# A change to a kernel

A Trainium2 kernel in raw Bass. Each change is traced through the code before it is run; then its result is given, and at the end why.

## The inputs

From the reference program:

~~~python
D_MODEL = 1024
BATCH = 1
SEQ = 256
DEPTH = 2
N_HEADS = 8
QK_NOPE_DIM = 128
QK_ROPE_DIM = 64
QK_DIM = QK_NOPE_DIM + QK_ROPE_DIM
V_HEAD_DIM = 128
Q_LORA_RANK = 384
KV_LORA_RANK = 256
ROPE_THETA = 10000.0
Q_BLOCK = 128
POOL_WINDOWS = (2, 4, 8, 16)
N_POOL_GROUPS = 4
POOL_GROUP_DIM = 128
POOL_DIM = N_POOL_GROUPS * POOL_GROUP_DIM
N_BRANCHES = 2
IN_DIM = POOL_DIM + Q_LORA_RANK + KV_LORA_RANK + QK_ROPE_DIM + N_BRANCHES * D_MODEL
SPLIT_POINTS = (POOL_DIM,
                POOL_DIM + Q_LORA_RANK,
                POOL_DIM + Q_LORA_RANK + KV_LORA_RANK,
                POOL_DIM + Q_LORA_RANK + KV_LORA_RANK + QK_ROPE_DIM)
D_FF = 2816
NORM_EPS = 1e-6
kernel_name = "macaron_gated_pool_mla_trunk"
_drawn_inputs = setup_inputs
def setup_inputs(seed: int = 0) -> dict:
    key = jax.random.key(seed)
    ks = jax.random.split(key, 24)
    f32 = jnp.float32
    def w(k, shape, fan_in):
        return jax.random.normal(k, shape, f32) * (fan_in ** -0.5)
    def gain(k, shape):
        return 1.0 + 0.02 * jax.random.normal(k, shape, f32)
    L, D = DEPTH, D_MODEL
    offsets = jax.random.randint(ks[1], (BATCH, 1), 0, 4096, dtype=jnp.int32)
    positions = offsets + jnp.arange(SEQ, dtype=jnp.int32)[None, :]
    return {
        "x": jax.random.normal(ks[0], (BATCH, SEQ, D), f32),
        "positions": positions,
        "norm_ffn1": gain(ks[2], (L, D)),
        "ffn1_up": w(ks[3], (L, D, 2 * D_FF), D),
        "ffn1_down": w(ks[4], (L, D_FF, D), D_FF),
        "norm_mix": gain(ks[5], (L, D)),
        "w_in": w(ks[6], (L, D, IN_DIM), D),
        "b_gate": 0.02 * jax.random.normal(ks[7], (L, N_BRANCHES * D), f32),
        "pool_maps": w(ks[8], (L, N_POOL_GROUPS, POOL_GROUP_DIM, POOL_GROUP_DIM), POOL_GROUP_DIM),
        "pool_scale": 1.0 + 0.1 * jax.random.normal(ks[9], (L, POOL_DIM), f32),
        "w_pool_proj": w(ks[10], (L, POOL_DIM, D), POOL_DIM),
        "q_latent_norm": gain(ks[11], (L, Q_LORA_RANK)),
        "w_uq": w(ks[12], (L, Q_LORA_RANK, N_HEADS * QK_DIM), Q_LORA_RANK),
        "kv_latent_norm": gain(ks[13], (L, KV_LORA_RANK)),
        "w_ukv": w(ks[14], (L, KV_LORA_RANK, N_HEADS * (QK_NOPE_DIM + V_HEAD_DIM)), KV_LORA_RANK),
        "w_attn_proj": w(ks[15], (L, N_HEADS * V_HEAD_DIM, D), N_HEADS * V_HEAD_DIM),
        "w_out": w(ks[16], (L, D, D), D),
        "norm_ffn2": gain(ks[17], (L, D)),
        "ffn2_up": w(ks[18], (L, D, 2 * D_FF), D),
        "ffn2_down": w(ks[19], (L, D_FF, D), D_FF),
        "final_norm": gain(ks[20], (D,)),
    }
def setup_inputs(seed=0):
    import zlib
    import numpy as np
    out = dict(_drawn_inputs(seed))
    spreads = {}
    factors = {'norm_ffn1': 4.667,
     'norm_mix': 4.07,
     'b_gate': 8.0,
     'q_latent_norm': 8.0,
     'kv_latent_norm': 8.0,
     'norm_ffn2': 5.67,
     'final_norm': 2.956}
    for name, (base, spread) in spreads.items():
        noise = np.random.default_rng([zlib.crc32(name.encode()), seed]).standard_normal(out[name].shape)
        drawn = base * np.exp(spread * noise) if base else spread * noise
        out[name] = __import__('jax').numpy.asarray(drawn.astype(out[name].dtype))
    for name, factor in factors.items():
        out[name] = (out[name] * factor).astype(out[name].dtype)
    return out
~~~

## The kernel

This version passes the check below. Parts that the changes do not touch are left out, as marked.

~~~python
import numpy as np
from contextlib import ExitStack
import concourse.bass as bass
from concourse import mybir
F32 = mybir.dt.float32
F32R = mybir.dt.float32r
I32 = mybir.dt.int32
ACT = mybir.ActivationFunctionType
ALU = mybir.AluOpType
AX = mybir.AxisListType
P = 128
S, D, DEPTH = 256, 1024, 2
TB = S // P
# ... lines 14 to 18 left out
PG = len(WINDOWS)
RAMP = max(WINDOWS)
POOL = PG * P
FF = 2816
# ... lines 23 to 29 left out
CH = 256
NCH = FF // CH
KCH = CH // P
GROUP = 2048
WARM, KEEP = 4, 3
RING = 3
N512 = 512
# ... lines 37 to 39 left out
QW = 2 * QK
FFN_GROUPS = 3 * NCH
M_Q, M_KV, M_POOL, M_G0, M_G1, M_G2, M_MAPS, M_G3 = 0, 2, 4, 6, 8, 10, 12, 13
M_PAIR = 15
# ... lines 44 to 46 left out
MIX_GROUPS = M_WO + 4
MIX0 = FFN_GROUPS
FFN2_0 = FFN_GROUPS + MIX_GROUPS
GROUPS = 2 * FFN_GROUPS + MIX_GROUPS
UPS = (NCH, 1, NCH - 1)
SEVEN = NCH - 2
A11, A21, A12, A22, S1, S3, S2, S4 = range(8)
B11, B12, B21, B22 = range(4)
T1, T3, T2, T4 = range(4)
PLAIN, SUMS = 0, 1
FIRST = ((A11, PLAIN, B11, 4), (A12, PLAIN, B21, 0))
# ... lines 58 to 63 stand in the diff
TWO_PI = (6.28125, float(np.float32(0.0019350051879882812)), 3.0199159819344e-07)
PI_LOW = float(np.nextafter(np.float32(np.pi), np.float32(0)))
# ... lines 66 to 73 left out
GU_BANK, TR_BANK = 4, 6
# ... lines 75 to 77 left out
def shape_constants():
    causal = np.where(np.arange(P)[:, None] >= np.arange(P)[None, :], 0.0, MASKED).astype(np.float32)
    t = np.arange(S)
    window = np.zeros((S, PG, S), np.float32)
# ... lines 82 to 87 left out
    window = np.concatenate([window[:P].reshape(P, -1), window[P:, :, P:].reshape(P, -1)], axis=1)
# ... lines 89 to 99 left out
    def __init__(self, sem, per_layer, first=0):
        self.sem, self.per_layer, self.first = sem, per_layer, first
    def upto(self, layer, n):
        return layer * self.per_layer + (n + self.first)
def trunk(nc, x_in, positions, gains, ffn1_up, ffn1_down, w_in, b_gate, pool_maps, pool_scale,
          w_pool_proj, q_latent_norm, w_uq, kv_latent_norm, w_ukv, w_attn_proj, w_out,
          ffn2_up, ffn2_down, c_causal, c_window, c_inv_count, c_rotary, out):
    with ExitStack() as ctx:
# ... lines 108 to 111 left out
        def event(name, per_layer, first=0):
            return Event(sem(name), per_layer, first)
        x = sb("x", [P, TB, D])
        xs = sb("xs", [P, TB, D])
        raw = sb("raw", [P, RING, GROUP])
        w_hi = sb("w_hi", [P, RING, GROUP], F32R)
        w_lo = sb("w_lo", [P, RING, GROUP], F32R)
        xT = sb("xT", [P, 2, KD, S], F32R)
        pair1 = sb("pair1", [P, 2, KD, S], F32R)
        small_T = sb("small_T", [P, 2, 4 * S], F32R)
# ... lines 122 to 124 left out
        window = sb("window", [P, PG * (S + P)], F32R)
        gates = sb("gates", [P, TB, 2 * D])
        scores = sb("scores", [P, 2, 3 * S])
# ... lines 128 to 132 left out
        hid_sums = sb("hid_sums", [P, 2, S])[:, :, :]
# ... lines 134 to 137 left out
        psum = ctx.enter_context(nc.psum_tensor("psum", [P, 8, N512], F32))
        silu_sb = scores[:, 0, 0:TB * CH].rearrange("p (t n) -> p t n", t=TB)
        act_sb = scores[:, 1, 0:TB * CH].rearrange("p (t n) -> p t n", t=TB)
        tmp = scores[:, :, :].rearrange("p a n -> p (a n)")[:, 0:PG * S]
        poolT = oT[:, :, 0:PG, :]
        tsum = xs[:, :, :].rearrange("p a n -> p (a n)")
# ... lines 144 to 149 stand in the diff
        kvlat_s = xs[:, 1, 0:TB * 3 * P].rearrange("p (t n) -> p t n", t=TB)
        rot_a = xs[:, 1, 3 * S:3 * S + TB * ROPE].rearrange("p (t n) -> p t n", t=TB)
# ... lines 152 to 174 left out
        raw_landed = [sem(f"raw_landed{i}") for i in range(RING)]
# ... lines 176 to 185 left out
        const_landed, out_landed = sem("const_landed"), sem("out_landed")
        gain_landed, latg_landed, bias_landed = sem("gain_landed"), sem("latg_landed"), sem("bias_landed")
        w_hi_done = event("w_hi_done", GROUPS)
        w_lo_done = event("w_lo_done", GROUPS, RING)
        w_used = event("w_used", GROUPS, RING)
# ... lines 191 to 202 left out
        ms_done = event("ms_done", 3 * TB)
        rstd_done = event("rstd_done", 3 * TB)
# ... lines 205 to 215 stand in the diff
        sumB_step = event("sumB_step", 2 * 3 * SEVEN)
        sumB_hi, sumB_lo = event("sumB_hi", 2 * 2 * SEVEN), event("sumB_lo", 2 * 2 * SEVEN)
        m1_copied, joined = event("m1_copied", 2), event("joined", 2 * 8)
# ... lines 219 to 264 left out
        def y_ready(eng, L, s, h, t):
            n = TB * h + t
            if s != 2:
                g = FFN_GROUPS if s == 1 else GROUPS
                if n == 3:
                    eng.wait_ge(w_used.sem, w_used.upto(L, g))
# ... lines 271 to 274 left out
            else:
                eng.wait_ge(w_used.sem, w_used.upto(L, MIX0 + M_WO + 2 * h + 2))
        def tr_view(bank):
            return psum[:, bank, :].rearrange("p (k n) -> p k n", k=4)
        def hid_cols(j):
            return slice(KCH * S, 2 * KCH * S) if j == NCH - 1 else slice(0, KCH * S)
        def gu_bank(j, t):
            if not isinstance(j, int) or 2 <= j < NCH - 1:
                return WORK_BANK
            return {0: (4, 5), 1: (WORK_BANK, 7), NCH - 1: (WORK_BANK, 4)}[j][t]
        def tr_bank(j):
# ... lines 286 to 293 stand in the diff
            return f * FFN2_0 + (1 if isinstance(j, int) and j == 0 else 3 * j)
        def rope_rows(p):
# ... lines 296 to 345 left out
        def _(sp):
            def load(L, q, r, src, dst=None):
# ... lines 348 to 350 left out
                sp.wait_ge(w_lo_done.sem, w_lo_done.upto(L, RING * q + r + 1 - RING))
                sp.sem_inc(loads_begun, 1)
                sp.dma_start(dst, src).then_inc(raw_landed[r], 16)
            def load_up(L, f, q, r, j, a, room=None):
                src = ups[f][L, a * 4 * P:(a + 1) * 4 * P, :].rearrange("(k p) (u n) -> p k u n", p=P, u=2)
                dst = (raw[:, r, :] if room is None else room).rearrange("p (k u n) -> p k u n", k=4, u=2)
                load(L, q, r, src[:, :, 0, bass.ds(j * CH, CH)], dst[:, :, 0, :])
                sp.dma_start(dst[:, :, 1, :], src[:, :, 1, bass.ds(j * CH, CH)]).then_inc(raw_landed[r], 16)
            def load_seven(L, f, q, j):
                sp.wait_ge(sumB_step.sem, sumB_step.upto(L, (f * SEVEN + j - 1) * 3 + 3))
# ... lines 361 to 366 stand in the diff
                src = ups[0][0, a * 4 * P:(a + 1) * 4 * P, :].rearrange("(k p) (u n) -> p k u n", p=P, u=2)
                dst = raw[:, a, :].rearrange("p (k u n) -> p k u n", k=4, u=2)
                for k in range(4):
                    sp.dma_start(dst[:, k], src[:, k, :, 0:CH]).then_inc(first_landed[a][k], 16)
                    if (a, k) == (0, 1):
                        sp.dma_start(x[:, 1, half(0)], x_in[0, blk(1), half(0)]).then_inc(x_landed[0][1], 16)
            def ffn(L, f):
                q0 = f * FFN2_0 // RING
                if L == 0 and f == 0:
                    load_first(0)
                    for t in range(TB):
                        sp.dma_start(x[:, t, half(1)], x_in[0, blk(t), half(1)]).then_inc(x_landed[1][t], 16)
                    load_first(1)
                else:
                    load_up(L, f, q0, 0, 0, 0)
                    load_up(L, f, q0, 1, 0, 1)
# ... lines 383 to 393 stand in the diff
                    load(L, (MIX0 + m) // RING, m % RING, mix_source(m, L))
                ffn(L, 1)
            for t, h in ((0, 0), (0, 1), (1, 1)):
                sp.wait_ge(out_rows[h], t + 1)
                sp.dma_start(out_v[:, t, half(h)], xs[:, t, half(h)]).then_inc(out_landed, 16)
            sp.wait_ge(out_landed, 16 * TB * 2)
        @block.gpsimd
        def _(pool):
            def broadcast(dst, src, landed):
                return pool.dma_start(dst, src.to_broadcast(list(dst.shape))).then_inc(landed, 16)
# ... lines 404 to 409 left out
            def load_tables():
                pool.wait_ge(act_done.sem, act_done.upto(0, 4 * TB))
                pool.dma_start(freq, c_rotary).then_inc(pos_landed, 16)
                for i in range(4):
                    pool.dma_start(pos_f_i[i * HALF:(i + 1) * HALF, :],
                                   positions[0:1, i * QUAD:(i + 1) * QUAD].to_broadcast([HALF, QUAD])).then_inc(pos_landed, 16)
# ... lines 416 to 422 stand in the diff
            def rsqrt(dst, src, width, done):
                return pool.tensor_tensor(dst, src, half_neg[:, 0:width], ALU.pow).then_inc(done, 1)
# ... lines 425 to 429 left out
            def rot_op(ins):
# ... lines 431 to 433 left out
                if step[0] % STEPS_EACH == 0:
                    pool.wait_ge(act_done.sem, act_done.upto(0, 4 * TB + step[0] // STEPS_EACH))
# ... lines 436 to 442 left out
            def rotary_angles():
# ... lines 444 to 446 left out
                tensor(angle[:, 0:QUAD], pos_f, freq[:, 0:QUAD], ALU.mult)
# ... lines 448 to 454 stand in the diff
                        scalar(product, turns, -c * unit, ALU.mult)
# ... lines 456 to 480 left out
            def next_gain(L, s):
# ... lines 482 to 484 left out
                broadcast(gain[:, :], gains[bass.ds(L * 3 + s + 1, 1), :], gain_landed)
# ... lines 486 to 491 stand in the diff
                broadcast(lat_gain[:, 0:QR], q_latent_norm[bass.ds(L, 1), :], latg_landed)
                broadcast(lat_gain[:, QR:QR + KVR], kv_latent_norm[bass.ds(L, 1), :], latg_landed)
# ... lines 494 to 527 left out
        def _(act):
            def split(L, q, r, m=None, twos=0, room=None):
                per_layer = GROUPS // RING + 2 * UPS[r]
                act.wait_ge(raw_landed[r], (L * per_layer + q + 1 + twos - (2 if r < 2 else 0)) * 16)
                act.wait_ge(w_used.sem, w_used.upto(L, RING * q + r + 1 - RING))
# ... lines 533 to 538 stand in the diff
                act.activation(w_hi[:, 1, piece], raw[:, 1, piece],
                               ACT.Copy).then_inc(first_hi if k < 3 else w_hi_done.sem, 1)
            def first_norm(h, t):
# ... lines 542 to 545 left out
                act.activation(xT[:, 0, 4 * h:4 * h + 4, blk(t)], first_x(h, t), ACT.Copy).then_inc(norm_hi.sem, 1)
# ... lines 547 to 553 left out
            def begin():
                act.sem_inc(w_hi_done.sem, 1)
# ... lines 556 to 571 left out
                for i in range(2):
                    cols = slice(i * GROUP // 2, (i + 1) * GROUP // 2)
# ... lines 574 to 581 left out
            def high(L, after, n, dst, src, done):
                act.wait_ge(after.sem, after.upto(L, n))
                act.activation(dst, src, ACT.Copy).then_inc(done.sem, 1)
# ... lines 585 to 599 left out
            def silu(L, f, j):
                if isinstance(j, int) and j == 0:
                    act.wait_ge(rstd_done.sem, rstd_done.upto(L, 2 * TB * f + TB))
                for t in range(TB):
                    silu_rows(L, f, j, t)
            def silu_rows(L, f, j, t):
                products(act, L, gu_done, f * NCH + j, t, gu_group(f, j))
# ... lines 607 to 627 stand in the diff
                cols = slice(2 * i * N512, 2 * (i + 1) * N512)
                act.wait_ge(sumB_step.sem, sumB_step.upto(L, (f * SEVEN + d) * 3 + (1, 3)[i]))
                act.activation(tsum_hi[:, cols], tsum[:, cols], ACT.Copy).then_inc(sumB_hi.sem, 1)
                if i:
                    act.sem_inc(w_hi_done.sem, 1)
            def sumB(L, f, d):
                for i in range(2):
                    sumB_half(L, f, d, i)
            def ffn(L, f):
                q0 = f * FFN2_0 // RING
                u0, u2 = f * UPS[0], f * UPS[2]
                if f == 0 and L == 0:
# ... lines 640 to 642 left out
                    silu_rows(0, 0, 0, 1)
                else:
                    silu(L, f, 0)
# ... lines 646 to 674 stand in the diff
                    split_mix(L, 0)
                elif L < DEPTH - 1:
                    split(L + 1, 0, 0, None, 1)
                hidden(L, f, j)
            def operands(L, p, which):
                for part in which:
# ... lines 681 to 690 left out
                    act.activation(flat(pair(p, part), 0), src, ACT.Copy).then_inc(part_hi.sem, 1)
# ... lines 692 to 867 left out
        def _(dve):
# ... lines 869 to 872 left out
            def minus(dst, a, b):
                return dve.tensor_tensor(dst, a, b, ALU.subtract)
            def split(L, q, r, m=None, room=None):
                dve.wait_ge(w_hi_done.sem, w_hi_done.upto(L, RING * q + r + 1))
                for dst, src in split_pieces(m):
                    last = minus(dst(w_lo[:, r, :]), src(raw[:, r, :] if room is None else room),
                                 dst(w_hi[:, r, :].bitcast(F32)))
                last.then_inc(w_lo_done.sem, 1)
# ... lines 881 to 885 left out
            def low(L, high_done, n, dst, src, hi, done):
                dve.wait_ge(high_done.sem, high_done.upto(L, n))
                minus(dst, src, hi.bitcast(F32)).then_inc(done.sem, 1)
# ... lines 889 to 979 left out
            def begin():
# ... lines 981 to 1000 left out
                for i in range(2):
# ... lines 1002 to 1005 left out
                    cols = slice(i * GROUP // 2, (i + 1) * GROUP // 2)
# ... lines 1007 to 1049 left out
            def hidden_product(L, f, j):
                for t in range(TB):
                    hidden_rows(L, f, j, t)
            def hidden_rows(L, f, j, t):
                n = (f * NCH + j) * TB + t + 1
# ... lines 1055 to 1060 stand in the diff
            def half_split(L, q, r, i):
                if i == 0:
                    dve.wait_ge(w_hi_done.sem, w_hi_done.upto(L, RING * q + r + 1))
                cols = slice(i * GROUP // 2, (i + 1) * GROUP // 2)
# ... lines 1065 to 1078 stand in the diff
                dve.wait_ge(sumA_step.sem, sumA_step.upto(L, n + 1))
# ... lines 1080 to 1085 stand in the diff
            def plainB(L, f, d):
                dve.wait_ge(plainB_hi.sem, plainB_hi.upto(L, f * SEVEN + d + 1))
                minus(quad(w_lo[:, 1, :], B11), quad(raw[:, 1, :], B11), quad(w_hi[:, 1, :], B11).bitcast(F32))
                rest = slice(B21 * N512, GROUP)
                minus(w_lo[:, 1, rest], raw[:, 1, rest], w_hi[:, 1, rest].bitcast(F32)).then_inc(plainB_lo.sem, 1)
            def addB_first(L, f, d):
                dve.wait_ge(raw_landed[1], (L * (GROUPS // RING + 2 * UPS[1]) + f * FFN2_0 // RING + d + (f + 1) * UPS[1]) * 16)
                if not (isinstance(d, int) and d == 0):
                    dve.wait_ge(sumB_lo.sem, sumB_lo.upto(L, (f * SEVEN + d) * 2))
                b = raw[:, 1, :].rearrange("p (k c n) -> p k c n", k=2, c=2)
                minus(tsum[:, 0:2 * N512].rearrange("p (c n) -> p c n", c=2), b[:, :, 1, :],
                      b[:, 0, :, :]).then_inc(sumB_step.sem, 1)
            def addB_second(L, f, d):
                n = (f * SEVEN + d) * 3
                dve.wait_ge(sumB_step.sem, sumB_step.upto(L, n + 1))
                minus(quad(tsum, T2), quad(raw[:, 1, :], B22), quad(tsum, T1)).then_inc(sumB_step.sem, 1)
                dve.wait_ge(sumB_step.sem, sumB_step.upto(L, n + 2))
                minus(quad(tsum, T4), quad(raw[:, 1, :], B21), quad(tsum, T2)).then_inc(sumB_step.sem, 1)
            def addB(L, f, d):
                addB_first(L, f, d)
                addB_second(L, f, d)
            def sumB_half(L, f, d, i):
# ... lines 1108 to 1119 stand in the diff
                mul_add(x[:, t, half(h)], src, 0.5, x[:, t, half(h)]).then_inc(joined.sem, 1)
            def join_first(L, f):
                dve.wait_ge(w_used.sem, w_used.upto(L, RING * (f * FFN2_0 // RING + SEVEN) + 2))
                dve.wait_ge(m1_copied.sem, m1_copied.upto(L, f + 1))
                into_x(L, f, 1, 0, 0, m1, 0)
                dve.tensor_tensor(u2, psum[:, 6, :], m1, ALU.add).then_inc(joined.sem, 1)
                dve.wait_ge(joined.sem, joined.upto(L, 8 * f + 2))
                dve.tensor_tensor(u3, psum[:, 7, :], u2, ALU.add).then_inc(joined.sem, 1)
# ... lines 1128 to 1133 left out
            def ffn(L, f):
                q0 = f * FFN2_0 // RING
                hidden_product(L, f, 0)
                if f == 0 and L == 0:
                    split(0, 1, 0, None, early_room)
                    addB_first(L, f, 0)
                else:
                    addB_first(L, f, 0)
# ... lines 1142 to 1172 stand in the diff
                hidden(L, f, j)
                if f == 0:
# ... lines 1175 to 1177 left out
            def gate(L, c):
                for t in range(TB):
                    g = gates[:, t, c * N512:(c + 1) * N512]
                    dve.wait_ge(bias_landed, (L + 1) * 16 * TB)
# ... lines 1182 to 1412 left out
        def _(pe):
# ... lines 1414 to 1417 left out
            def wait(ev, L, n):
                pe.wait_ge(ev.sem, ev.upto(L, n))
            def weights(L, q, r):
                wait(w_lo_done, L, RING * q + r + 1)
                return w_hi[:, r, :], w_lo[:, r, :]
# ... lines 1423 to 1439 left out
            def project(w, width, bank, a, stat_T, halves, done=None, before=None, piece=None):
                hi, lo = w
                for t in range(TB):
                    if before is not None:
                        before(t)
                    for k in range(4):
                        if piece is not None and t == 0:
                            piece(k)
                        cols = slice(k * width, (k + 1) * width)
# ... lines 1449 to 1471 left out
            def whole_products(bank):
# ... lines 1473 to 1488 left out
                nc.tensor.sem_inc(w_used.sem, 1)
            def turn_hidden(L, f, j):
                wait(act_done, L, (f * NCH + j) * TB + TB)
                for t in range(TB):
                    for k in range(KCH):
                        last = nc.tensor.transpose(psum[:, tr_bank(j), k * S + t * P:k * S + (t + 1) * P],
                                                   act_sb[:, t, k * P:(k + 1) * P], ident[:, :])
                last.then_inc(hid_tr.sem, 1)
            def down(L, f, q, r, j, between=None):
                hi, lo = weights(L, q, r)
                at = hid_cols(j).start
                final = j == NCH - 1
# ... lines 1501 to 1507 stand in the diff
                    if i and between is not None:
                        between(i)
                    for k in range(KCH):
                        cols = slice(k * D + n * N512, k * D + (n + 1) * N512)
# ... lines 1512 to 1517 left out
                last.then_inc(w_used.sem, 1)
            def seven(d, which):
                for a, kind, b, bank in which:
                    hi, lo = ((w_hi[:, 1, :], w_lo[:, 1, :]), (tsum_hi, tsum_lo))[kind]
                    tile = slice(a * P, (a + 1) * P)
                    last = passes(psum[:, bank, :], small_T[:, 0, tile], small_T[:, 1, tile], quad(hi, b), quad(lo, b),
                                  first=(isinstance(d, int) and d == 0),
                                  last=(isinstance(d, int) and d == SEVEN - 1 and bank >= 4))
                return last
# ... lines 1527 to 1534 stand in the diff
                    if t:
                        last.then_inc(w_used.sem, 1)
                if t == 0:
                    last.then_inc(gu_done.sem, 1)
            def ffn(L, f):
                q0 = f * FFN2_0 // RING
                gu = (GU_BANK, GU_BANK + 1)
                if f == 0 and L == 0:
                    whole_products(gu)
                    def next_piece(k):
                        if k < 3:
                            pe.wait_ge(first_lo, k + 1)
                        else:
                            wait(w_lo_done, 0, 2)
# ... lines 1549 to 1554 left out
                def next_half(k):
                    if k == 0:
                        pe.wait_ge(next_half_lo, 1)
                    elif k == 2:
                        wait(w_lo_done, 0, 3)
                def second_chunk():
                    banks = (gu_bank(1, 0), gu_bank(1, 1))
                    if f == 0 and L == 0:
                        project((w_hi[:, 2, :], w_lo[:, 2, :]), N512, banks, 0, xT, 2, piece=next_half)
                    else:
# ... lines 1565 to 1598 stand in the diff
                    wait(joined, L, 8 * f + 2)
                    down(L, f, q0 + j, 1, j - 1, turn_last)
                def turn_last(i):
                    if i == 2:
                        turn_hidden(L, f, NCH - 1)
                def turn_next(i):
# ... lines 1605 to 1611 stand in the diff
                if f and L == DEPTH - 1:
                    down(L, f, q0 + NCH - 1, 2, NCH - 1)
# ... lines 1614 to 1621 left out
            def pair_queries(L, p):
                hi, lo = mix_weights(L, M_PAIR + 2 * p)
                for part, tile0, count in ((QN, 0, 2), (QRO, 2, 1)):
                    free(L, p, part)
                    for i in range(count):
                        for k in range(3):
                            cols = slice(k * QW + (tile0 + i) * P, k * QW + (tile0 + i + 1) * P)
# ... lines 1629 to 1633 left out
            def pair_keys(L, p):
                hi, lo = mix_weights(L, M_PAIR + 2 * p + 1)
                free(L, p, KN)
                for i in range(2):
                    for k in range(2):
                        cols = slice(k * N512 + i * 2 * P, k * N512 + i * 2 * P + P)
# ... lines 1640 to 1713 left out
            def pool_mix(L):
                hi, lo = mix_weights(L, M_MAPS)
# ... lines 1716 to 1829 left out
~~~

## The check

Each version is built for the chip and then run in the instruction-level simulator with its race detector on. The run must end, and the outputs must be finite and agree with the reference within bounds. A version can fail by a data race, a semaphore race, a deadlock, NaN or inf, wrong values, a read of memory that it has not written, or a refusal by the build. The simulator fills memory that was never written with NaN and refuses most reads of bytes that still belong to an earlier tile. The race detector takes semaphore waits and drains, with what follows from them, as order. Queue order serves between TensorE's matmuls and transposes, except in the row-tile case below; on another engine it does not order a compute instruction's write after an earlier compute instruction's read, whatever the distance. It also counts as data races, when nothing orders them, two engines on one PSUM bank and 32-partition quadrant, reads included; two matmuls from different row tiles of one tiling mode into one bank and quadrant; and two Pool instructions in which different Q7 cores both read or both write the same 16 partitions, the cores being counted from each operand's start partition. A wait on an engine's compute instruction covers its earlier compute instructions. Most reads of SBUF or PSUM bytes last written under another tensor's name are refused, padding included.

## Change 1, to the kernel above

~~~diff
--- before.py
+++ after.py
@@ -58,6 +58,9 @@
 SECOND = ((S4, PLAIN, B22, 1), (S1, SUMS, T1, 5), (S3, SUMS, T3, 7))
 THIRD = ((S2, SUMS, T2, 6), (A22, SUMS, T4, 2))
 WORK_BANK = 3
+BLOCK = 32
+BLOCKS = P // BLOCK
+MOVED = 16 * BLOCKS
 assert GROUPS % RING == 0 and FFN2_0 % RING == 0 and FFN_GROUPS % RING == 0
 QUARTER_TURN = float(np.float32(np.pi / 2))
 ROUND = 1.5 * 2.0 ** 23
@@ -144,6 +147,7 @@
         tsum_hi, tsum_lo = (oT[:, i, :, :].rearrange("p a n -> p (a n)") for i in range(2))
         m1, u2, u3 = (tsum[:, i * N512:(i + 1) * N512] for i in range(3))
         hidT = scores[:, :, 2 * S:3 * S]
+        hid_rows = [hidT[:, t, :].rearrange("p (i k c) -> p k i c", i=4, k=KCH) for t in range(TB)]
         mixT = xp[:, :, :].rearrange("p s (g t) -> p s g t", g=PG)
         xpt = xp[:, :, :].rearrange("p s (t n) -> p s t n", t=TB)
         qlat_s = xs[:, 0, 0:TB * QR].rearrange("p (t n) -> p t n", t=TB)
@@ -205,11 +209,17 @@
         gu_done = event("gu_done", 2 * NCH)
         silu_done = event("silu_done", 2 * NCH * TB)
         act_done = event("act_done", 2 * NCH * TB)
-        hid_tr = event("hid_tr", 2 * NCH)
+        hid_tr = event("hid_tr", 2 * 2)
         hid_hi = event("hid_hi", 2)
         hid_lo = event("hid_lo", 2)
-        hid_copied = event("hid_copied", 2 * (SEVEN + 1))
-        plainA_hi, plainA_lo = event("plainA_hi", 2 * (SEVEN + 1)), event("plainA_lo", 2 * (SEVEN + 1))
+        hid_copied = event("hid_copied", 2)
+        hid_turned = [event(f"hid_turned{t}", 2 * SEVEN) for t in range(TB)]
+        hid_stored = [event(f"hid_stored{t}", 2 * SEVEN * 16) for t in range(TB)]
+        hid_moved = [event(f"hid_moved{t}", 2 * SEVEN * MOVED) for t in range(TB)]
+        hid_blocks = nc.dram_tensor("hid_blocks", (TB, BLOCKS, BLOCKS, BLOCK, KCH * BLOCK), F32, kind="Internal").ap()
+        half_hi, half_lo = event("half_hi", 2 * 2 * (SEVEN - 1)), event("half_lo", 2 * SEVEN)
+        plain_used = event("plain_used", 2 * SEVEN)
+        plainA_hi, plainA_lo = event("plainA_hi", 2 * (SEVEN + 1) * TB), event("plainA_lo", 2 * (SEVEN + 1) * TB)
         sumA_step = event("sumA_step", 2 * 3 * SEVEN)
         sumA_hi, sumA_lo = event("sumA_hi", 2 * SEVEN), event("sumA_lo", 2 * SEVEN)
         plainB_hi, plainB_lo = event("plainB_hi", 2 * SEVEN), event("plainB_lo", 2 * SEVEN)
@@ -286,8 +296,17 @@
             return TR_BANK if isinstance(j, int) and j in (0, NCH - 1) else WORK_BANK
         def quad(v, i):
             return v[:, i * N512:(i + 1) * N512]
-        def hid_tile(v, i):
-            return v[:, i % 4 // 2, i % 2 * P:(i % 2 + 1) * P]
+        def hid_sum(i):
+            i -= S1
+            return hid_sums[:, i // 2, i % 2 * P:(i % 2 + 1) * P].rearrange("p (i c) -> p i c", i=4)
+        def tile_rows(v, t):
+            return v.rearrange("p (k t i c) -> p t k i c", k=KCH, t=TB, i=4)[:, t]
+        def moved_count(f, d):
+            return (f * SEVEN + d) * MOVED
+        def plain_count(f, d, t):
+            return (f * (SEVEN + 1) + d) * TB + t + 1
+        def half_count(f, j, r):
+            return (f * (SEVEN - 1) + j - 2) * 2 + (1 if r else 2)
         def two(v):
             return v.rearrange("p (a n) -> p a n", a=2)
         def gu_group(f, j):
@@ -361,6 +380,15 @@
                 sp.sem_inc(loads_begun, 1)
                 sp.dma_start(raw[:, 1, :].rearrange("p (k n) -> p k n", k=KCH),
                              downs[f][L, bass.ds(j * CH, CH), :].rearrange("(k p) n -> p k n", p=P)).then_inc(raw_landed[1], 16)
+            def store_hidden(L, f, j, t):
+                sp.wait_ge(hid_turned[t].sem, hid_turned[t].upto(L, f * SEVEN + j))
+                sp.dma_start(hid_blocks[t].rearrange("m i r e -> (i r) m e"),
+                             silu_sb[:, t, :].rearrange("p (m e) -> p m e", m=BLOCKS)).then_inc(hid_stored[t].sem, 16)
+            def fetch_hidden(L, f, j, t):
+                sp.wait_ge(hid_stored[t].sem, hid_stored[t].upto(L, (f * SEVEN + j) * 16))
+                for m in range(BLOCKS):
+                    dst = hidT[m * BLOCK:(m + 1) * BLOCK, t, :].rearrange("r (i e) -> r i e", i=BLOCKS)
+                    sp.dma_start(dst, hid_blocks[t, m].rearrange("i r e -> r i e")).then_inc(hid_moved[t].sem, 16)
             def load_down(L, f, q, r, j):
                 load(L, q, r, downs[f][L, bass.ds(j * CH, CH), :].rearrange("(k p) n -> p k n", p=P))
             def load_first(a):
@@ -383,11 +411,22 @@
                 load_up(L, f, q0, 2, 1, 0)
                 load_up(L, f, q0 + 1, 0, 1, 1, early_room if L == 0 and f == 0 else None)
                 load_down(L, f, q0 + 1, 1, 0)
-                with nc.sync.Fori(2, NCH) as j:
+                load_up(L, f, q0 + 1, 2, 2, 0)
+                load_up(L, f, q0 + 2, 0, 2, 1)
+                load_seven(L, f, q0 + 2, 1)
+                store_hidden(L, f, 1, 0)
+                fetch_hidden(L, f, 1, 0)
+                store_hidden(L, f, 1, 1)
+                with nc.sync.Fori(3, NCH) as j:
                     load_up(L, f, q0 + j - 1, 2, j, 0)
+                    fetch_hidden(L, f, j - 2, 1)
                     load_up(L, f, q0 + j, 0, j, 1)
+                    store_hidden(L, f, j - 1, 0)
                     load_seven(L, f, q0 + j, j - 1)
+                    fetch_hidden(L, f, j - 1, 0)
+                    store_hidden(L, f, j - 1, 1)
                 load_down(L, f, q0 + NCH - 1, 2, NCH - 1)
+                fetch_hidden(L, f, SEVEN, 1)
             for L in range(DEPTH):
                 ffn(L, 0)
                 for m in range(MIX_GROUPS):
@@ -416,7 +455,6 @@
                 with nc.allow_non_contiguous_dma(reason="256 positions"):
                     pool.dma_start(pos_col_i[:, :], positions.rearrange("b (t p) -> p (b t)", p=P)).then_inc(pos_landed, 16)
                 pool.dma_start(causal[:, P:], c_causal).then_inc(const_landed, 16)
-                pool.dma_start(window[:, :], c_window.bitcast(F32R)).then_inc(const_landed, 16)
                 broadcast(inv_count[:, :], c_inv_count, const_landed)
                 with nc.allow_non_contiguous_dma(reason="1024 scales"):
                     pool.dma_start(pscale[:, :, :], pool_scale.rearrange("l (g p) -> p l g", p=P)).then_inc(const_landed, 16)
@@ -448,7 +486,10 @@
                 for t in range(TB):
                     cols = slice(QUAD + t * HALF, QUAD + (t + 1) * HALF)
                     tensor(angle[:, cols], freq[:, cols], pos_col[:, t:t + 1].to_broadcast([P, HALF]), ALU.mult)
+                pool.dma_start(window[:, :], c_window.bitcast(F32R)).then_inc(const_landed, 16)
                 for unit in (1024.0, 1.0):
+                    if unit == 1.0:
+                        broadcast(gates[:, 1, :], b_gate[0:1, :], bias_landed)
                     scalar(turns, angle, 1.0 / (2 * np.pi * unit), ALU.mult, ROUND, ALU.add)
                     scalar(turns, turns, -ROUND, ALU.add)
                     for c in TWO_PI:
@@ -486,6 +527,8 @@
             pool.wait_ge(exponent_set, 1)
             def rest(L):
                 for t in range(TB):
+                    if L == 0 and t:
+                        continue
                     pool.wait_ge(plainB_hi.sem, plainB_hi.upto(L, SEVEN - TB + t))
                     broadcast(gates[:, t, :], b_gate[bass.ds(L, 1), :], bias_landed)
                 pool.wait_ge(plainB_hi.sem, plainB_hi.upto(L, SEVEN))
@@ -533,6 +576,14 @@
                 for dst, src in split_pieces(m):
                     last = act.activation(dst(w_hi[:, r, :]), src(raw[:, r, :] if room is None else room), ACT.Copy)
                 last.then_inc(w_hi_done.sem, 1)
+            def half_split(L, f, q, r, j, twos):
+                per_layer = GROUPS // RING + 2 * UPS[r]
+                act.wait_ge(raw_landed[r], (L * per_layer + q + 1 + twos - (2 if r < 2 else 0)) * 16)
+                act.wait_ge(w_used.sem, w_used.upto(L, RING * q + r + 1 - RING))
+                for i in range(2):
+                    cols = slice(i * GROUP // 2, (i + 1) * GROUP // 2)
+                    act.activation(w_hi[:, r, cols], raw[:, r, cols],
+                                   ACT.Copy).then_inc(w_hi_done.sem if i else half_hi.sem, 1)
             def first_split(k):
                 act.wait_ge(first_landed[1][k], 16)
                 piece = slice(k * N512, (k + 1) * N512)
@@ -607,21 +658,33 @@
                 act.activation(silu_sb[:, t, :], psum[:, gu_bank(j, t), 0:CH], ACT.Silu,
                                scale=rstd(t)).then_inc(silu_done.sem, 1)
             def hidden(L, f, j):
-                high(L, hid_tr, f * NCH + j + 1, small_T[:, 0, hid_cols(j)], psum[:, TR_BANK, :], hid_hi)
-            def copy_hidden(L, f, j):
-                if not (isinstance(j, int) and j == 0):
-                    act.wait_ge(plainA_lo.sem, plainA_lo.upto(L, f * (SEVEN + 1) + j))
-                high(L, hid_tr, f * NCH + j + 1, hidT, two(psum[:, tr_bank(j), :]), hid_copied)
-            def plainA(L, f, d):
-                if not (isinstance(d, int) and d == 0):
-                    act.wait_ge(w_used.sem, w_used.upto(L, RING * (f * FFN2_0 // RING + d) + 2))
-                high(L, hid_copied, f * (SEVEN + 1) + d + 1, two(small_T[:, 0, 0:N512]), hidT, plainA_hi)
+                high(L, hid_tr, 2 * f + 2, small_T[:, 0, hid_cols(j)], psum[:, TR_BANK, :], hid_hi)
+            def copy_hidden(L, f):
+                act.wait_ge(hid_tr.sem, hid_tr.upto(L, 2 * f + 1))
+                for t in range(TB):
+                    last = act.activation(hid_rows[t], tile_rows(psum[:, tr_bank(0), :], t), ACT.Copy)
+                last.then_inc(hid_copied.sem, 1)
+            def sums_free(L, f, d):
+                act.wait_ge(w_used.sem, w_used.upto(L, RING * (f * FFN2_0 // RING + d) + 2))
+            def plainA(L, f, d, t):
+                if isinstance(d, int) and d == 0:
+                    act.wait_ge(hid_copied.sem, hid_copied.upto(L, f + 1))
+                else:
+                    if t == 0:
+                        act.wait_ge(plain_used.sem, plain_used.upto(L, f * SEVEN + d))
+                    else:
+                        sums_free(L, f, d)
+                    act.wait_ge(hid_moved[t].sem, hid_moved[t].upto(L, moved_count(f, d)))
+                act.activation(tile_rows(small_T[:, 0, 0:N512], t), hid_rows[t], ACT.Copy).then_inc(plainA_hi.sem, 1)
             def sumA(L, f, d):
                 high(L, sumA_step, (f * SEVEN + d) * 3 + 3, two(small_T[:, 0, N512:2 * N512]), hid_sums, sumA_hi)
             def plainB(L, f, d):
                 q = f * FFN2_0 // RING + d + 1
                 act.wait_ge(raw_landed[1], (L * (GROUPS // RING + 2 * UPS[1]) + q - 1 + (f + 1) * UPS[1]) * 16)
-                act.wait_ge(w_used.sem, w_used.upto(L, RING * q + 2 - RING))
+                if isinstance(d, int) and d == 0:
+                    act.wait_ge(w_used.sem, w_used.upto(L, RING * q + 2 - RING))
+                else:
+                    act.wait_ge(plain_used.sem, plain_used.upto(L, f * SEVEN + d))
                 act.activation(quad(w_hi[:, 1, :], B11), quad(raw[:, 1, :], B11), ACT.Copy)
                 act.activation(w_hi[:, 1, B21 * N512:], raw[:, 1, B21 * N512:], ACT.Copy).then_inc(plainB_hi.sem, 1)
             def sumB_half(L, f, d, i):
@@ -646,29 +709,32 @@
                     split(L, q0 + 1, 0, None, u0 + 2)
                 plainB(L, f, 0)
                 sumB_half(L, f, 0, 0)
-                copy_hidden(L, f, 0)
-                plainA(L, f, 0)
+                copy_hidden(L, f)
+                plainA(L, f, 0, 0)
+                plainA(L, f, 0, 1)
                 sumA(L, f, 0)
                 split(L, q0 + 1, 2, None, u2 + 2)
                 sumB_half(L, f, 0, 1)
                 silu(L, f, 1)
                 split(L, q0 + 2, 0, None, u0 + 3)
-                copy_hidden(L, f, 1)
                 with nc.scalar.Fori(2, NCH - 1) as j:
-                    plainA(L, f, j - 1)
+                    plainA(L, f, j - 1, 0)
                     plainB(L, f, j - 1)
+                    silu_rows(L, f, j, 0)
+                    sums_free(L, f, j - 1)
+                    sumB_half(L, f, j - 1, 0)
+                    sumB_half(L, f, j - 1, 1)
+                    plainA(L, f, j - 1, 1)
                     sumA(L, f, j - 1)
-                    silu_rows(L, f, j, 0)
-                    sumB(L, f, j - 1)
-                    split(L, q0 + j, 2, None, u2 + j + 1)
+                    half_split(L, f, q0 + j, 2, j, u2 + j + 1)
                     silu_rows(L, f, j, 1)
-                    split(L, q0 + j + 1, 0, None, u0 + j + 2)
-                    copy_hidden(L, f, j)
+                    half_split(L, f, q0 + j + 1, 0, j, u0 + j + 2)
                 j = NCH - 1
-                plainA(L, f, SEVEN)
-                high(L, plainA_hi, f * (SEVEN + 1) + SEVEN + 1, m1, psum[:, 4, :], m1_copied)
+                plainA(L, f, SEVEN, 0)
+                high(L, plainA_hi, plain_count(f, SEVEN, 0), m1, psum[:, 4, :], m1_copied)
                 split(L, q0 + j, 1, None, (f + 1) * UPS[1])
                 silu_rows(L, f, j, 0)
+                plainA(L, f, SEVEN, 1)
                 split(L, q0 + j, 2, None, u2 + UPS[2])
                 silu_rows(L, f, j, 1)
                 if f == 0:
@@ -1055,6 +1121,10 @@
                 dve.wait_ge(silu_done.sem, silu_done.upto(L, n))
                 dve.scalar_tensor_tensor(out=act_sb[:, t, :], in0=psum[:, gu_bank(j, t), CH:2 * CH], scalar=rstd(t),
                                          in1=silu_sb[:, t, :], op0=ALU.mult, op1=ALU.mult).then_inc(act_done.sem, 1)
+            def turn_blocks(L, f, j, t):
+                dve.wait_ge(act_done.sem, act_done.upto(L, (f * NCH + j) * TB + t + 1))
+                dve.transpose(silu_sb[:, t, :].rearrange("p (m k c) -> p m k c", m=BLOCKS, k=KCH),
+                              act_sb[:, t, :].rearrange("p (k m c) -> p m k c", m=BLOCKS, k=KCH)).then_inc(hid_turned[t].sem, 1)
             def hidden(L, f, j):
                 low(L, hid_hi, f + 1, small_T[:, 1, hid_cols(j)], psum[:, TR_BANK, :],
                     small_T[:, 0, hid_cols(j)], hid_lo)
@@ -1065,14 +1135,33 @@
                 last = minus(w_lo[:, r, cols], raw[:, r, cols], w_hi[:, r, cols].bitcast(F32))
                 if i:
                     last.then_inc(w_lo_done.sem, 1)
-            def plainA(L, f, d):
-                low(L, plainA_hi, f * (SEVEN + 1) + d + 1, two(small_T[:, 1, 0:N512]), hidT,
-                    two(small_T[:, 0, 0:N512]), plainA_lo)
+            def up_halves(L, f, q, r, j):
+                if j is None:
+                    dve.wait_ge(w_hi_done.sem, w_hi_done.upto(L, RING * q + r + 1))
+                for i in range(2):
+                    if j is not None:
+                        if i:
+                            dve.wait_ge(w_hi_done.sem, w_hi_done.upto(L, RING * q + r + 1))
+                        else:
+                            dve.wait_ge(half_hi.sem, half_hi.upto(L, half_count(f, j, r)))
+                    cols = slice(i * GROUP // 2, (i + 1) * GROUP // 2)
+                    last = minus(w_lo[:, r, cols], raw[:, r, cols], w_hi[:, r, cols].bitcast(F32))
+                    if i:
+                        last.then_inc(w_lo_done.sem, 1)
+                    elif r == 0:
+                        last.then_inc(half_lo.sem, 1)
+            def plainA(L, f, d, t):
+                dve.wait_ge(plainA_hi.sem, plainA_hi.upto(L, plain_count(f, d, t)))
+                minus(tile_rows(small_T[:, 1, 0:N512], t), hid_rows[t],
+                      tile_rows(small_T[:, 0, 0:N512], t).bitcast(F32)).then_inc(plainA_lo.sem, 1)
             def addA(L, f, d):
                 n = (f * SEVEN + d) * 3
-                tile = lambda i: hid_tile(hidT if i < 4 else hid_sums, i)
-                dve.wait_ge(hid_copied.sem, hid_copied.upto(L, f * (SEVEN + 1) + d + 1))
-                if not (isinstance(d, int) and d == 0):
+                tile = lambda i: hid_rows[i % 2][:, i // 2] if i < S1 else hid_sum(i)
+                if isinstance(d, int) and d == 0:
+                    dve.wait_ge(hid_copied.sem, hid_copied.upto(L, f + 1))
+                else:
+                    for t in range(TB):
+                        dve.wait_ge(hid_moved[t].sem, hid_moved[t].upto(L, moved_count(f, d)))
                     dve.wait_ge(sumA_lo.sem, sumA_lo.upto(L, f * SEVEN + d))
                 dve.tensor_tensor(tile(S1), tile(A21), tile(A22), ALU.add)
                 minus(tile(S3), tile(A11), tile(A21)).then_inc(sumA_step.sem, 1)
@@ -1080,6 +1169,7 @@
                 minus(tile(S2), tile(S1), tile(A11)).then_inc(sumA_step.sem, 1)
                 dve.wait_ge(sumA_step.sem, sumA_step.upto(L, n + 2))
                 minus(tile(S4), tile(A12), tile(S2)).then_inc(sumA_step.sem, 1)
+                dve.sem_inc(w_lo_done.sem, 1)
             def sumA(L, f, d):
                 low(L, sumA_hi, f * SEVEN + d + 1, two(small_T[:, 1, N512:2 * N512]), hid_sums,
                     two(small_T[:, 0, N512:2 * N512]), sumA_lo)
@@ -1108,12 +1198,6 @@
                 cols = slice(2 * i * N512, 2 * (i + 1) * N512)
                 dve.wait_ge(sumB_hi.sem, sumB_hi.upto(L, (f * SEVEN + d) * 2 + i + 1))
                 minus(tsum_lo[:, cols], tsum[:, cols], tsum_hi[:, cols].bitcast(F32)).then_inc(sumB_lo.sem, 1)
-                if i:
-                    dve.wait_ge(sumB_lo.sem, sumB_lo.upto(L, (f * SEVEN + d) * 2 + 2))
-                    dve.sem_inc(w_lo_done.sem, 1)
-            def sumB(L, f, d):
-                for i in range(2):
-                    sumB_half(L, f, d, i)
             def into_x(L, f, n, t, h, src, after):
                 if after:
                     dve.wait_ge(joined.sem, joined.upto(L, 8 * f + after))
@@ -1142,31 +1226,47 @@
                     split(L, q0 + 1, 0)
                 plainB(L, f, 0)
                 addA(L, f, 0)
-                plainA(L, f, 0)
+                plainA(L, f, 0, 0)
+                plainA(L, f, 0, 1)
                 sumA(L, f, 0)
                 addB_second(L, f, 0)
                 sumB_half(L, f, 0, 0)
-                hidden_product(L, f, 1)
+                hidden_rows(L, f, 1, 0)
+                turn_blocks(L, f, 1, 0)
+                hidden_rows(L, f, 1, 1)
+                turn_blocks(L, f, 1, 1)
                 sumB_half(L, f, 0, 1)
                 split(L, q0 + 1, 2)
-                split(L, q0 + 2, 0)
-                with nc.vector.Fori(2, NCH - 1) as j:
+                def body(j):
+                    up_halves(L, f, q0 + j, 0, None if isinstance(j, int) and j == 2 else j - 1)
+                    if not (isinstance(j, int) and j == 2):
+                        sumB_half(L, f, j - 2, 1)
+                    plainA(L, f, j - 1, 0)
+                    plainB(L, f, j - 1)
+                    addB_first(L, f, j - 1)
+                    hidden_rows(L, f, j, 0)
+                    turn_blocks(L, f, j, 0)
+                    addB_second(L, f, j - 1)
                     addA(L, f, j - 1)
-                    plainA(L, f, j - 1)
-                    plainB(L, f, j - 1)
+                    plainA(L, f, j - 1, 1)
                     sumA(L, f, j - 1)
-                    hidden_rows(L, f, j, 0)
-                    addB(L, f, j - 1)
-                    sumB(L, f, j - 1)
-                    half_split(L, q0 + j, 2, 0)
+                    sumB_half(L, f, j - 1, 0)
+                    if isinstance(j, int) and j == SEVEN:
+                        sumB_half(L, f, j - 1, 1)
+                    up_halves(L, f, q0 + j, 2, j)
                     hidden_rows(L, f, j, 1)
-                    half_split(L, q0 + j, 2, 1)
-                    split(L, q0 + j + 1, 0)
+                    turn_blocks(L, f, j, 1)
+                body(2)
+                with nc.vector.Fori(3, SEVEN) as j:
+                    body(j)
+                body(SEVEN)
                 j = NCH - 1
-                plainA(L, f, SEVEN)
+                up_halves(L, f, q0 + j, 0, j - 1)
+                plainA(L, f, SEVEN, 0)
                 join_first(L, f)
                 hidden_rows(L, f, j, 0)
                 split(L, q0 + j, 1)
+                plainA(L, f, SEVEN, 1)
                 join_second(L, f)
                 hidden_rows(L, f, j, 1)
                 split(L, q0 + j, 2)
@@ -1501,7 +1601,7 @@
                 if final:
                     wait(hid_lo, L, f + 1)
                 else:
-                    wait(plainA_lo, L, (f + 1) * (SEVEN + 1))
+                    wait(plainA_lo, L, plain_count(f, SEVEN, 1))
                     wait(act_done, L, (f * NCH + NCH - 1) * TB + 1)
                 order = [(t, n) for n in range(2) for t in range(TB)] if final and not (f and L == DEPTH - 1) else [(t, n) for t in range(TB) for n in range(2)]
                 for i, (t, n) in enumerate(order):
@@ -1527,8 +1627,12 @@
             def up_rows(L, f, j, t):
                 q0 = f * FFN2_0 // RING
                 for a, (q, r) in enumerate(((q0 + j - 1, 2), (q0 + j, 0))):
-                    hi, lo = weights(L, q, r)
+                    hi, lo = (w_hi[:, r, :], w_lo[:, r, :]) if a and t == 0 else weights(L, q, r)
                     for k in range(4):
+                        if a and t == 0 and k == 0:
+                            wait(half_lo, L, f * SEVEN + j - 1)
+                        elif a and t == 0 and k == 2:
+                            weights(L, q, r)
                         cols = slice(k * N512, (k + 1) * N512)
                         last = passes(psum[:, gu_bank(j, t), :], xT[:, 0, 4 * a + k, blk(t)], xT[:, 1, 4 * a + k, blk(t)],
                                       hi[:, cols], lo[:, cols], first=(a == 0 and k == 0), last=(a == 1 and k == 3))
@@ -1565,34 +1669,37 @@
                         project(weights(L, q0, 2), N512, banks, 0, xT, 2)
                     turn_hidden(L, f, 0)
                     project(weights(L, q0 + 1, 0), N512, banks, 1, xT, 2, gu_done)
-                    wait(plainA_lo, L, f * (SEVEN + 1) + 1)
+                    wait(plainA_lo, L, plain_count(f, 0, 1))
                     wait(plainB_lo, L, f * SEVEN + 1)
                     seven(0, FIRST)
                     wait(sumA_lo, L, f * SEVEN + 1)
                     wait(sumB_lo, L, f * 2 * SEVEN + 1)
                     seven(0, SECOND[:2])
                     wait(act_done, L, (f * NCH + 1) * TB + TB)
-                    seven(0, SECOND[2:])
-                    turn_hidden(L, f, 1)
-                    wait(w_lo_done, L, RING * (q0 + 1) + 2)
-                    seven(0, THIRD).then_inc(w_used.sem, 1)
+                    seven(0, SECOND[2:]).then_inc(plain_used.sem, 1)
+                    third(0)
+                def third(d):
+                    wait(sumB_lo, L, (f * SEVEN + d) * 2 + 2)
+                    wait(plainA_lo, L, plain_count(f, d, 1))
+                    seven(d, THIRD).then_inc(w_used.sem, 1)
                 def chunk(j):
                     d = j - 1
-                    wait(hid_copied, L, f * (SEVEN + 1) + d + 1)
+                    wait(act_done, L, (f * NCH + j - 1) * TB + TB)
                     up_rows(L, f, j, 0)
-                    wait(plainA_lo, L, f * (SEVEN + 1) + d + 1)
+                    if not (isinstance(d, int) and d == 1):
+                        third(d - 1)
+                    wait(plainA_lo, L, plain_count(f, d, 0))
                     wait(plainB_lo, L, f * SEVEN + d + 1)
                     seven(d, FIRST)
                     wait(act_done, L, (f * NCH + j) * TB + 1)
                     up_rows(L, f, j, 1)
                     wait(sumA_lo, L, f * SEVEN + d + 1)
-                    wait(w_lo_done, L, RING * (q0 + j) + 2)
-                    seven(d, SECOND)
-                    turn_hidden(L, f, j)
-                    seven(d, THIRD).then_inc(w_used.sem, 1)
+                    wait(sumB_lo, L, (f * SEVEN + d) * 2 + 1)
+                    seven(d, SECOND).then_inc(plain_used.sem, 1)
                 def last_chunk():
                     j = NCH - 1
-                    wait(hid_copied, L, (f + 1) * (SEVEN + 1))
+                    third(SEVEN - 1)
+                    wait(act_done, L, (f * NCH + j - 1) * TB + TB)
                     up_rows(L, f, j, 0)
                     wait(m1_copied, L, f + 1)
                     up_rows(L, f, j, 1)
@@ -1605,7 +1712,8 @@
                     if i == 3:
                         turn_norm(L, 2 * f + 1, 0, 0)
                 second_chunk()
-                with nc.tensor.Fori(2, NCH - 2) as j:
+                chunk(2)
+                with nc.tensor.Fori(3, NCH - 2) as j:
                     chunk(j)
                 chunk(NCH - 2)
                 last_chunk()
~~~

### Trace

1. The diff, hunk by hunk.
   - BLOCK=32, BLOCKS=4, MOVED=64, and `hid_rows`, a view of `hidT` per t.
   - Events: `hid_tr` and `hid_copied` shrink. New are `hid_turned/stored/moved[t]`, DRAM `hid_blocks`, `half_hi/lo` and `plain_used`. `plainA` counts are now per t.
   - Helpers: `hid_sum`, `tile_rows` and the count functions.
   - SP: `store_hidden`, `fetch_hidden`, and a loop from 3 to NCH with them interleaved.
   - Pool: the `window` load moves into the rotary work, and an early bias broadcast goes to `gates[:, 1, :]`.
   - ACT: `half_split`, plainA per t, `sums_free`, a new loop order.
   - DVE: `turn_blocks`, `up_halves`, `addA` on `hid_rows`, `body(j)`. The `w_lo_done` increment for the slot-1 group moves into `addA`.
   - PE: `half_lo` waits, `third` delayed into the next chunk, `plain_used`, no `turn_hidden` for middle chunks.

2. Sizes. NCH = 2816/256 = 11 and SEVEN = 9. `hid_blocks` is (2,4,4,32,64). One store per t writes 128 rows of 4 pieces of 64 and adds 16. A fetch is 4 DMAs of 32 rows, so it adds 64 = MOVED.

3. Layout. `turn_blocks` views `act_sb[t]` as (m,k,c) and writes `silu_sb[t]` as (m,k,c). Each 32×32 block turns in place, as the Trainium skill describes VectorE's transpose, so row i*32+r, block (m,k), column c holds act[i*32+c, k*128+m*32+r]. The store keeps (m,i,r,e). The fetch puts row m*32+r, column i*64+k*32+c. `hid_rows[t]` reads `(i k c)`, so the row is a feature and i,c are the token. `tile_rows` writes (k t i c), tile index 2k+t, which gives A11=0, A21=1, A12=2, A22=3. In `addA`, `hid_rows[i % 2][:, i // 2]` agrees. The values are right if the order is right.

4. Does the `w_lo_done` count stay in order? Body(j) increments for (q0+j,0), then the `addA` `dve.sem_inc` stands for (q0+j,1), then `up_halves(..., 2, j)` for (q0+j,2). The `sem_inc` follows a wait on `sumA_step` n+2, whose instruction is later than the (q0+j,0) split. The order holds. PE now waits on `sumB_lo` for the sums.

5. `w_used` order. chunk(j) runs up_rows t=0, `third(j-2)` for (q0+j-1,1), FIRST, then up_rows t=1 for (q0+j-1,2) and (q0+j,0). `last_chunk` puts third(8) first, for (q0+9,1). `sums_free(d)` at d=j-1 asks for 3(q0+j-1)+2, which is exactly third(j-2). Consistent.

6. `half_lo`: the r=0 calls are j=2..9 in the bodies and j=10 after, nine per f. PE waits f*9+j-1, 1 to 9. `half_hi`: ACT makes two for each j=2..9. `half_count` gives the odd number for r=2 and the even for r=0 of the same ACT trip, and DVE passes j-1 for the r=0 split. Both agree.

7. Can small_T or w_hi be overwritten early? plainA t=0 and plainB wait for `plain_used`, raised after SECOND. FIRST reads A11, A12, B11, B21 and SECOND reads B22. THIRD reads A22 among the plain tiles, and that half (t=1) waits on `sums_free`. Sound.

8. Can silu_sb or hid_blocks be overwritten while a DMA reads them? `silu_rows(j+1, 0)` follows ACT's `plainA(j, 0)`, which waited on `hid_moved[0]` for chunk j, hence on the store and fetch. For t=1, `plainA(j, 1)` stands before `silu_rows(j+1, 1)`. DVE's next write of act_sb waits on `silu_done`, and the next store waits on that chain. Ordered.

9. Is `hidT` free when a fetch overwrites it? Chunk 1: DVE does `addA(0)`, `plainA(0,0)`, `plainA(0,1)` and then `turn_blocks(1, t)`. The fetch follows `hid_stored`, which follows `hid_turned`, so all reads are covered.

10. Chunk 2, t=0. On DVE, body(2) runs `plainA(1,0)`, `plainB(1)`, `addB_first(1)`, `hidden_rows(2,0)`, `turn_blocks(2,0)`, `addB_second(1)`, `addA(1)`, `plainA(1,1)`. Here `addA(1)` reads chunk 1 from `hid_rows[0]`: A11 in S3 and S2, A12 in S4. It stands after the `turn_blocks(2,0)` that raises `hid_turned[0]` to 2.

11. What does SP wait for before `fetch_hidden(2, 0)`? It is in trip j=3:
    - `load_up(q0+2, 2)`: `w_lo_done` for (q0+1,2), before body(2).
    - `fetch_hidden(1, 1)`: `hid_stored[1]` of chunk 1.
    - `load_up(q0+3, 0)`: `w_lo_done` for (q0+2,0), the head of body(2).
    - `store_hidden(2, 0)`: `hid_turned[0]` >= 2.
    - `load_seven(q0+3, 2)`: `sumB_step` >= (0+1)*3+3 = 6, the last instruction of `addB_second(1)`.
    - the fetch itself: `hid_stored[0]` >= 32.
    
    The strongest DVE point is the end of `addB_second(1)`, and `addA(1)` is the next call. A wait covers earlier instructions, not later ones.

12. Could another path close it? `addA` raises `sumA_step` and `w_lo_done` for (q0+2,1). No printed SP wait before this fetch uses the first, and `load_seven` does not wait on `w_lo_done`. The next load needing a `w_lo_done` above that is `load_up(q0+3, 2)`, threshold (q0+2,2), in trip 4 and after the fetch. Three lines inside `load` are left out, but the passing code's shown waits there give no `addA` order.

13. How near are the two in time? `addA(1)` also waits on `hid_moved[1]` of chunk 1, whose DMAs SP issues in trip 3, shortly before. So `addA(1)` cannot start until that fetch lands, while the chunk 2 store proceeds alongside, and no wait holds the `fetch_hidden(2,0)` after it until `addA(1)` has read. The order is not merely formally missing. For comparison, the t=1 fetch of chunk 2 comes in trip 4 after `load_up(q0+3,2)`, which waits for the (q0+2,2) split, placed after `addA(1)` and `plainA(1,1)`. That half is closed.

14. A middle trip, J=5: `fetch_hidden(5,0)` sits behind `sumB_step` of d=4 while `addA(4)` comes after it. The same gap recurs for every J from 2 to 9.

15. Deadlock: `addA(j-1)` needs `fetch_hidden(j-1,1)` in SP trip j+1 behind `load_up(q0+j,2)`, which needs only (q0+j-1,2) from the earlier body. ACT's `sums_free(j-1)` needs third(j-2), which needs up_rows t=0 and the sumB half at the head of the body. No cycle appears. The bias broadcast into `gates` depends on aliases whose lines are left out.

16. Weighing. Layouts, counts and slot reuse agree. The fault is the DMA write of `hidT[:, 0]` for the next chunk against DVE's `addA` reads of the current one, which no wait orders on any schedule. It is first met at chunk 2 of the first FFN. The race detector is expected to report it before wrong values could be compared.

Verdict before the run: it fails with a data race (chance of passing: 10 in 100).

### Result

The version failed with a data race.

~~~text
RaceCondition: Single-core race (core 0)
WRITE(scores) without proper synchronization with prior op READ(scores) which is DVE instruction #55, but this WRITE is only synchronized with DVE instructions through #52. The current op is SDMA packets on HWDGE queue of SP (qSPDynamicHW) engines 0,1,2,3,4,5,6,7,8,9,10,11,12,13,14,15 (#37 on engine 0).
Prior Instruction I-2358 : DVE TensorTensor wait:S[sumA_step]>=4 out=[dt.float32@hid_sums_set+256:[[512, 128], [1, 128]]] in=[dt.float32@hid_sums_set:[[512, 128], [1, 128]], dt.float32@scores_set+512:[[1536, 128], [64, 4], [1, 32]]] op=AluOpType.subtract  update:S[sumA_step]++1
Current Instruction I-160 :  SP DMACopy wait:S[hid_stored0]>=R[SP_tmp_157] out=[dt.float32@scores_set+512:[[1536, 32], [64, 4], [1, 64]]] in=[dt.float32@hid_blocks_set:[[64, 32], [2048, 4], [1, 64]]] queue=qSPDynamicHW mode=Copy oob_is_err=True cce_op=AluOpType.bypass single_packet=False ant_dge_precooked=True  update:S[hid_moved0]+=16
~~~

## Trying a fix

Steps 10 and 11 found this. I-2358, DVE #55 with `sumA_step`>=4, is the S2 step of `addA(1)` reading A11; I-160 is block 0 of `fetch_hidden(2, 0)`. DVE #52 ends `addB_second(1)`. SP must wait until `sumA_step` counts all three steps of the previous `addA`.

~~~diff
--- before.py
+++ after.py
@@ -387,4 +387,5 @@
             def fetch_hidden(L, f, j, t):
                 sp.wait_ge(hid_stored[t].sem, hid_stored[t].upto(L, (f * SEVEN + j) * 16))
+                sp.wait_ge(sumA_step.sem, sumA_step.upto(L, (f * SEVEN + j - 1) * 3 + 3))
                 for m in range(BLOCKS):
                     dst = hidT[m * BLOCK:(m + 1) * BLOCK, t, :].rearrange("r (i e) -> r i e", i=BLOCKS)
~~~

The third `sumA_step` increment of `addA(j - 1)` follows every read of both halves of `hidT`, so the fetch comes after them in every trip. That call needs only the earlier `fetch_hidden(j - 1, 1)`, which SP has already issued, so no cycle appears. Later increments need this fetch, so the count cannot race. The moved `window` load and early bias broadcast may still hide an alias fault, since their buffers rest on left-out lines. Chance of passing: 77 in 100.

The patched version passed the check.

The pass confirms that the missing order was the fault; the patched version was not run on a chip. It cures it, giving up the overlap of the next t=0 fetch with `addA`; the t=1 wait is redundant. "follows every read of both halves" is false: `plainA(L, f, j - 1, 1)` reads later, covered through `load`. "needs only" is false: `hid_moved[0]` and `sumA_lo` also count. The alias doubt guessed at left-out lines.

## Why change 1 failed

A wait on an engine's compute instruction covers that instruction and its earlier compute instructions, as the check states, never later ones. Before the change, `copy_hidden` waited on `plainA_lo`, raised after `addA` on DVE. The Trainium skill's overview says engines meet only through semaphores and calls unsynchronised access a real hazard, so a chip would be exposed too. No chip run tested whether values are actually corrupted.

The trace in hindsight. Steps 10 to 12 decided it: DVE call order, SP's waits before the fetch, and the missing path from `addA`. Recounted, they hold: `sumB_step` 6, `hid_stored` 32, `hid_turned` 2.

Step 12 left three lines inside `load` unseen; the message's "only synchronized with DVE instructions through #52" settles that doubt. Step 15 left the `gates` aliases open; the patched version keeps the early broadcast and the moved `window` load, and the check reported no fault there. Step 13's finding that the t=1 half is closed holds, and it covers the `plainA` read that comes after the last `sumA_step` increment.

To carry over. When a copy into a buffer moves from an engine to a DMA queue, list every compute reader of the old contents and find, for each part of the buffer, a wait on the issuing queue (or an explicit drain, where the reader is the issuing engine's own compute) that orders the copy after this reader: on the reader's instruction, on a later compute instruction or drain of its engine, or on one that is itself ordered after these by other waits; a wait on the data's source does not by itself cover readers of the destination.
